# A change to a kernel

A Trainium2 kernel in raw Bass. Each change is traced through the code before it is run; then its result is given, and at the end why.

## The inputs

From the reference program:

~~~python
D_MODEL = 1024
BATCH = 1
SEQ = 256
DEPTH = 1
D_MIX = D_MODEL
D_LRU = D_MIX // 2
D_ATTN = D_MIX - D_LRU
N_LRU_BLOCKS = 8
LRU_BLOCK = D_LRU // N_LRU_BLOCKS
CONV_WIDTH = 4
LRU_C = 8.0
N_HEADS = 8
HEAD_DIM = D_ATTN // N_HEADS
MOBA_BLOCK = 256
MOBA_TOPK = 3
Q_CHUNK = 32
REL_BUCKETS = 32
REL_MAX_DIST = 128
N_GROUPS = 4
EXPERTS_PER_GROUP = 8
N_EXPERTS = N_GROUPS * EXPERTS_PER_GROUP
EXPERT_TOPK = 2
D_EXPERT = 256
MOE_ROWS = 128
LN_EPS = 1e-5
DEEPNORM_ALPHA = (2.0 * DEPTH) ** 0.25
DEEPNORM_BETA = (8.0 * DEPTH) ** -0.25
N_MOD = 6
D_IN_PROJ = 2 * D_LRU + 3 * D_ATTN
DEPTH_2 = 4
N_MIXERS = 3
N_SUB = 3
NORM_EPS = 1e-6
D_FF = 2816
MACARON_W = 0.5
N_A = (DEPTH_2 + 2) // 3
N_B = (DEPTH_2 + 1) // 3
N_C = DEPTH_2 // 3
N_A_VRES = max(N_A - 1, 0)
RW_HEAD = 64
RW_HEADS = D_MODEL // RW_HEAD
RW_DECAY_LORA = max(32, int(round(1.8 * D_MODEL ** 0.5 / 32)) * 32)
RW_AAA_LORA = max(32, int(round(1.8 * D_MODEL ** 0.5 / 32)) * 32)
RW_GN_EPS = 64e-5
MB_GROUPS = 8
def setup_inputs(seed=0):
    out = dict(first_inputs(seed))
    for name, value in second_inputs(seed + 1).items():
        if name != "x":
            out[name + "_2"] = value
    return out
def setup_inputs(seed=0):
    import zlib
    import numpy as np
    out = dict(_drawn_inputs(seed))
    spreads = {}
    factors = {'b_ada': 3.141,
     'conv_b': 7.651,
     'w_gate_a': 2.778,
     'b_gate_a': 8.0,
     'b_gate_x': 8.0,
     'norm_lru_g': 8.0,
     'norm_attn_g': 8.0,
     'b_router_group': 8.0,
     'b_router_expert': 26.595,
     'rw_w1_2': 8.0,
     'rw_w2_2': 8.0,
     'rw_a0_2': 6.151,
     'rw_k_k_2': 3.685,
     'rw_k_a_2': 3.339,
     'rw_ln_w_2': 5.434,
     'rw_ln_b_2': 8.0,
     'rw_v0_2': 64.0,
     'rw_v1_2': 21.52,
     'mb_conv_b_2': 7.457,
     'mb_D_2': 3.614,
     'mb_norm_g_2': 4.056,
     'sw_q_norm_2': 8.0,
     'sw_k_norm_2': 8.0,
     'sw_sinks_2': 64.0,
     'rw_v2_2': 8.0}
    for name, (base, spread) in spreads.items():
        noise = np.random.default_rng([zlib.crc32(name.encode()), seed]).standard_normal(out[name].shape)
        drawn = base * np.exp(spread * noise) if base else spread * noise
        out[name] = jnp.asarray(drawn.astype(out[name].dtype))
    for name, factor in factors.items():
        out[name] = (out[name] * factor).astype(out[name].dtype)
    return out
~~~

## The kernel

This version passes the check below. Parts that the changes do not touch are left out, as marked.

~~~python
from contextlib import ExitStack
import numpy as np
import concourse.bass as bass
from concourse import mybir
P = 128
SEQ = 256
D = 1024
KC = D // P
D_LRU, D_ATTN = 512, 512
HEADS_A, HEAD = 8, 64
REL_BUCKETS, REL_MAX_DIST = 32, 128
N_GROUPS, PER_GROUP = 4, 8
# ... lines 13 to 26 left out
LEVELS = 6
HALF = P // 2
# ... lines 29 to 47 left out
def expert_unit(w1, w3, w2):
    both = np.concatenate([w1, w3], axis=1)
# ... lines 50 to 218 left out
def const_plan():
    sizes = [("ident", P), ("ones", P), ("heads", P), ("below", HALF), ("above", LEVELS * HALF), ("strict", HALF), ("eye", HALF),
# ... lines 221 to 227 left out
def const_array():
# ... lines 229 to 234 left out
    put("ident", np.eye(P))
    put("ones", np.ones((P, P)))
    put("heads", (i[:, None] // HEAD == i[None, :] // HEAD).astype(np.float32))
    row, col = i[:, None] % HALF, np.arange(HALF)[None, :]
    above = []
    for level in range(LEVELS):
        half = 1 << level
        above.append((row // (2 * half) == col // (2 * half)) & (row % (2 * half) < half) & (col % (2 * half) >= half))
    put("below", ((row // 2 == col // 2) & (row % 2 == 1) & (col % 2 == 0)).astype(np.float32))
# ... lines 244 to 269 left out
        self.before = 0
# ... lines 271 to 276 left out
class Core:
    def __init__(self, nc, stream, cols_dram, consts_dram, place, fill):
# ... lines 279 to 311 left out
        self.psum = nc.alloc_psum_tensor("banks", [P, 8, 512], F32)
# ... lines 313 to 323 left out
    def const(self, name):
        at, n = const_plan()[0][name]
        return self.consts[:, at:at + n]
# ... lines 327 to 363 left out
    def used(self, pe, key, instruction, done=None):
# ... lines 365 to 370 left out
        elif last_of_unit:
            instruction.then_inc(self.freed.sem, self.freed.count(1))
    def project(self, pe, key, rhs, out, done=None, kcs=KC, m=P, arrived=None):
# ... lines 374 to 396 left out
def weight_parts(core, b, key, slots, kcs=KC):
# ... lines 398 to 404 left out
def project_split(core, pe, b, key, slots, x, out, done, kcs=KC):
# ... lines 406 to 412 left out
def project_first_pair(core, pe, keys, slots, x, bank, arrived, done, kcs=KC, per=1):
# ... lines 414 to 446 left out
    done = core.event("ada_step")
# ... lines 448 to 450 left out
def first_ada_stage(core, x_in, cent, squares):
# ... lines 452 to 456 left out
    bank = lambda h: core.psum[:, 4 + h % 4, :]
    with core.nc.Block() as block:
        x_loaded, consts_loaded, cols_loaded = (core.event(n) for n in ("x_loaded", "consts_loaded", "cols_loaded"))
        summed, mean_spread, centered, squared, square_sums, root_spread = (core.event(n) for n in (
            "x_summed", "x_spread", "centered", "squared", "square_sum", "spread"))
# ... lines 462 to 483 left out
        def _(act):
# ... lines 485 to 487 left out
            act.activation(core.zeros[:].rearrange("p (a t) -> p a t", t=P), core.const("zeros").unsqueeze(1).to_broadcast([P, 4, P]), ACT.Copy)
# ... lines 489 to 544 left out
def pair_sums(core, pool, squares, squared, paired, per=1, offset=0, pairs=KC // 2):
# ... lines 546 to 549 left out
def token_sums(core, pe, rows, bank, arrived, summed, n=KC, per=1, first=0):
    for c in range(first, first + n):
        if arrived and c % per == 0:
            pe.wait_ge(arrived.sem, arrived.at(c // per + 1))
        for t in range(2):
            last = pe.matmul(core.psum[:, bank + t, 0:1], rows[:, c, t * P:(t + 1) * P], core.const("ones")[:, 0:1],
                             start=(c == first), stop=(c == first + n - 1))
    last.then_inc(summed.sem, summed.count(1))
def paired_sums(core, pe, squares, bank, paired, squared, summed):
    ones = core.const("ones")[:, 0:1]
# ... lines 560 to 567 left out
def spread_tokens(core, pe, column, bank, spread, at=0):
    for t in range(2):
        last = pe.matmul(core.psum[:, bank, at + t * P:at + (t + 1) * P],
                         core.by_token[:, column + t:column + t + 1].to_broadcast([P, P]), core.const("ident"),
                         start=True, stop=True)
    last.then_inc(spread.sem, spread.count(1))
def sums_by_token(core, pe, rows, c, bank, heads):
    for t in range(2):
        at = t * heads + 2 * c
        last = pe.matmul(core.psum[:, bank, at:at + 2], rows[:, c, t * P:(t + 1) * P], core.const("heads")[:, 0:P:HEAD], start=True, stop=True)
    return last
def spread_by_token(core, pe, out, values, c, heads):
    for t in range(2):
        for half in range(2):
            at = t * heads + 2 * c + half
            last = pe.matmul(out[half * HEAD:(half + 1) * HEAD, t * P:(t + 1) * P], values[:, at:at + 1].to_broadcast([P, HEAD]),
                             core.const("ident"), start=True, stop=True)
    return last
def root_of_tokens(core, act, turn=0, n=2):
# ... lines 587 to 589 left out
def inverse_root_of_tokens(core, dve, bank, count, eps, turn=0, n=2):
# ... lines 591 to 599 left out
class NextNorm:
    def __init__(self, core, kind, squares, bank, eps=NORM_EPS, turn=0):
        self.core, self.kind, self.squares, self.bank, self.eps, self.turn = core, kind, squares, bank, eps, turn
        self.ready, self.squared, self.summed, self.spread = (core.event(n) for n in ("x_ready", "x_squared", "x_summed", "x_spread"))
# ... lines 604 to 607 left out
    def on_tensor(self, pe):
        core = self.core
        if self.kind == "mean":
# ... lines 611 to 613 left out
            spread_tokens(core, pe, 0, MEAN_BANK, self.spread)
        else:
# ... lines 616 to 618 left out
            spread_tokens(core, pe, 2, ROOT_BANK, self.spread)
# ... lines 620 to 649 left out
def center_stage(core, cent, squares, gain, shift, dst, pre=None, then=None):
    with core.nc.Block() as block:
        centered, squared, summed, spread, shifted = (
            core.event(n) for n in ("centered", "squared", "square_sum", "spread", "x_ready"))
        after = NextNorm(core, then, squares, 6, turn=1) if then else None
        center_paired = core.event("center_paired")
        @block.tensor
        def _(pe):
# ... lines 658 to 660 left out
            spread_tokens(core, pe, 2, ROOT_BANK, spread)
# ... lines 662 to 680 left out
        def _(dve):
# ... lines 682 to 687 left out
            dve.wait_ge(spread.sem, spread.at(1))
# ... lines 689 to 693 left out
def pair_norm_stage(core, rows, squares, gains):
    n = KC // 2
    with core.nc.Block() as block:
        squared, summed, spread = (core.event(x) for x in ("squared", "square_sum", "spread"))
        @block.tensor
        def _(pe):
# ... lines 700 to 703 left out
            for q in range(2):
                spread_tokens(core, pe, 2 + 2 * q, ROOT_BANK, spread, at=q * SEQ)
# ... lines 706 to 711 left out
        def _(dve):
            dve.wait_ge(summed.sem, summed.at(2))
            inverse_root_of_tokens(core, dve, 4, float(n * P), LN_EPS, n=4)
            dve.wait_ge(spread.sem, spread.at(2))
# ... lines 716 to 719 left out
def glu_stage(core, key, n, src, residual, ada=None, shift=None, early=0, pre=None, then=None, next_key=None, ahead=None):
# ... lines 721 to 727 left out
    after = NextNorm(core, then, core.buf(6), 0) if then else None
# ... lines 729 to 1025 left out
    core.split_early = len(ahead[0]) if ahead else 0
# ... lines 1027 to 1164 left out
        bank = lambda g: core.psum[:, 2 * g:2 * g + 2, :].rearrange("p b (c t) -> p (b c) t", t=SEQ)
# ... lines 1166 to 1217 left out
def attention_stage(core, heads, q, k, v, bias, out, s_buf, p_buf, pt_buf, sinks=None):
    scale = HEAD ** -0.5
    ident = core.const("ident")
    stat = lambda h, n: core.small[:, 64 + 16 * (h % 2) + 2 * n:64 + 16 * (h % 2) + 2 * n + 2]
    bank = lambda n, h: core.psum[:, 2 * n + h % 2, :].rearrange("p (a t) -> p a t", a=2)
    with core.nc.Block() as block:
# ... lines 1224 to 1226 left out
        def _(pe):
# ... lines 1228 to 1233 left out
            def turn(h):
# ... lines 1235 to 1237 left out
                for kt in range(2):
                    for t in range(2):
                        last = pe.transpose(bank(1, h)[:, kt, t * P:(t + 1) * P], p_buf(h)[:, t, kt * P:(kt + 1) * P], ident)
# ... lines 1241 to 1252 left out
            for h in range(heads):
                if h + 2 < heads:
# ... lines 1255 to 1258 left out
            attend(heads - 1)
        @block.vector
        def _(dve):
# ... lines 1262 to 1280 left out
            for h in range(heads):
                if h + 1 < heads:
# ... lines 1283 to 1285 left out
        def _(act):
# ... lines 1287 to 1306 left out
            for h in range(heads):
                if h + 1 < heads:
# ... lines 1309 to 1312 left out
            head_out(heads - 2)
            head_out(heads - 1)
# ... lines 1315 to 1317 left out
    after = NextNorm(core, "mean", None, 4)
# ... lines 1319 to 1353 left out
def output_stage(core, key, n, rows, high, low, slots, residual, pre, next_key=None):
    y = core.psum[:, 0:4, :].rearrange("p b (c t) -> p (b c) t", t=SEQ)
    after = NextNorm(core, "root", core.buf(9), 4)
# ... lines 1357 to 1410 left out
def moe_stage(core, u, residual, gate):
# ... lines 1412 to 1452 left out
    after = NextNorm(core, "mean", None, 0)
# ... lines 1454 to 1468 left out
    with nc.Block() as block:
        routed, softened, soft_in, chosen, ranked, placed, weighted, slot_gated, index_ready = (core.event(x) for x in (
            "routed", "softened", "soft_in", "gate_ready", "gate_turned", "gate_sb", "mixed", "evacuated", "gate_stored"))
        u_turned, tok_copied, gathered, y_copied, places_turned, places_copied, scattered, y_scaled = (core.event(x) for x in (
            "squared", "raw_copied", "projected", "centered", "padded", "norm_shifted", "square_sum", "scaled"))
# ... lines 1474 to 1488 left out
        def _(pe):
            ident, ones = core.const("ident"), core.const("ones")
            earlier = core.const("causal")[:, 0:P]
# ... lines 1492 to 1498 left out
            def turn_hidden(j):
# ... lines 1500 to 1502 left out
                for f in range(2):
                    last = pe.transpose(turned(j)[:, f * P:(f + 1) * P], hidden[j % 2][:, f * P:(f + 1) * P], ident)
# ... lines 1505 to 1542 left out
            def turn_places(w):
                if w < WINDOWS - 1:
                    pe.wait_ge(u_low.sem, u_low.at(2 * w + 4))
                for t in range(2):
                    last = pe.transpose(core.psum[:, 6, t * P:(t + 1) * P], places[:, w, t, :], ident)
# ... lines 1548 to 1571 left out
            for t in range(2):
                for c in range(KC):
                    last = pe.transpose(core.psum[:, 4 + 2 * t + c // 4, (c % 4) * P:(c % 4 + 1) * P], u[:, c, t * P:(t + 1) * P], ident)
# ... lines 1575 to 1853 left out
def window_projection_stage(core, rows, shift, qk, v_tok, squares, gains):
# ... lines 1855 to 1857 left out
    with core.nc.Block() as block:
        projected, u_high, u_low, v_high, v_low = (core.event(s) for s in ("projected", "u_high", "u_low", "v_high", "v_low"))
        squared, summed, scaled, rooted, inverse, spread = (
            core.event(s) for s in ("squared", "square_sum", "scaled", "rooted", "inverse", "spread"))
        heads = 24
        values = core.small[:, 256:256 + 2 * heads]
# ... lines 1864 to 1875 left out
        def _(pe):
            project_first_pair(core, pe, keys[0:2], slots, u, core.psum[:, 0, :], u_low, projected)
            def sums(g):
                pe.wait_ge(squared.sem, squared.at(g + 1))
                for c in (2 * g, 2 * g + 1):
                    last = sums_by_token(core, pe, squares, c, 0, heads)
                return last
            for b in range(2, 12):
                if b in (6, 8, 10):
                    sums(b // 2 - 3)
# ... lines 1886 to 1893 left out
            for g in (3, 4, 5):
                last = sums(g)
            last.then_inc(summed.sem, summed.count(1))
            pe.wait_ge(inverse.sem, inverse.at(1))
            for c in range(12):
                spread_by_token(core, pe, spread_bank(c), values, c, heads).then_inc(spread.sem, spread.count(1))
# ... lines 1900 to 1922 left out
        def _(dve):
# ... lines 1924 to 1939 left out
            dve.tensor_scalar(values, core.psum[:, 0, 0:2 * heads], 1.0 / HEAD, NORM_EPS, ALU.mult, ALU.add)\
# ... lines 1941 to 1943 left out
            for c in range(12):
                if c % 2 == 0:
                    dve.wait_ge(spread.sem, spread.at(c + 2))
# ... lines 1947 to 2128 left out
def sum_heads(core, pe, out, x):
    slide = core.const("slide")
# ... lines 2131 to 2134 left out
def spread_heads(core, pe, out, by_head):
    for h in range(RW_HEADS):
        base, c = HEAD * (h % 2), h // 2
        last = pe.matmul(out[base:base + HEAD, c * SEQ:(c + 1) * SEQ],
                         core.const("ident")[0:RW_HEADS, h:h + 1].to_broadcast([RW_HEADS, HEAD]), by_head, start=True, stop=True)
    return last
def rwkv_scale_stage(core, n, h, dx, x_w, x_g, x_a, r, k, v, lw, a, g):
# ... lines 2142 to 2151 left out
    with core.nc.Block() as block:
        names = ("raw_copied", "squared", "square_sum", "scaled", "rooted", "inverse", "spread", "bonus_in", "bonus_sums",
                 "w_ready", "centered", "k_mixed", "r_exp", "k_exp", "normed", "mixed", "projected", "a_projected",
                 "evacuated", "a_evacuated", "g_evacuated", "up_done", "narrow_ready", "padded", "v_first_stored")
        sig = {x: core.event(x) for x in names}
        def wait(eng, name, count):
            eng.wait_ge(sig[name].sem, sig[name].at(count))
# ... lines 2159 to 2169 left out
        def _(pool):
            pool.memset(narrow[32:HEAD, 1, :], 0.0)
            made(pool.memset(narrow[HEAD:P, 1, :], 0.0), "padded")
        @block.vector
        def _(dve):
# ... lines 2175 to 2184 left out
            for q in range(4):
                wait(dve, "evacuated", q + 1)
                for p in range(4 * q, 4 * q + 4):
                    last = dve.tensor_tensor_scan(by_chunk(lw)[:, p, :], core.const("ones"), by_chunk(lw)[:, p, :], 0.0, ALU.mult, ALU.add)
# ... lines 2189 to 2209 left out
            for q in range(4):
                wait(dve, "spread", q + 1)
# ... lines 2212 to 2225 left out
        def _(pe):
# ... lines 2227 to 2274 left out
            for c in range(KC):
                last = spread_by_token(core, pe, spread_bank(c // 2)[:, c % 2, :], values, c, RW_HEADS)
                if c % 2:
                    made(last, "spread")
            wait(pe, "narrow_ready", 4)
            wait(pe, "padded", 1)
# ... lines 2281 to 2284 left out
            for c in range(KC):
                last = pe.matmul(spread_bank(c // 2)[:, c % 2, :], core.const("heads"), bonus_in[:, c, :], start=True, stop=True)
# ... lines 2287 to 2333 left out
def rwkv_chunk_stage(core, r, k, v, a, b, squares, wides, tails, rest, centering):
# ... lines 2335 to 2342 left out
    t_, c_in = [piece(x, 0) for x in tails], [piece(x, 3) for x in tails]
# ... lines 2344 to 2348 left out
    bank = lambda q: core.psum[:, q, :]
    level_banks = lambda g: core.psum[:, 2 * g:2 * g + 2, :]
    banks = lambda g: core.psum[:, 4 + 2 * g:6 + 2 * g, :]
    zeros = core.zeros
    ident = core.const("ident")
    above = core.const("above").rearrange("p (l t) -> p l t", l=LEVELS)
    below, strict, eye = core.const("below"), core.const("strict"), core.const("eye")
    causal = core.const("causal").rearrange("p (a t) -> p a t", a=2)
    L = LEVELS - 1
    by_pair = lambda x: x.rearrange("p (c b) t -> p c b t", b=2)
# ... lines 2359 to 2361 left out
    pair_at = lambda h: slice((h // 2) * HEAD, (h // 2 + 1) * HEAD)
    second_at = lambda h: slice((h // 2 + 4) * HEAD, (h // 2 + 5) * HEAD)
    pairs_of = lambda x: x.rearrange("p b (c t) -> p c b t", c=4)
    first_half, second_half = slice(0, 4 * HEAD), slice(4 * HEAD, 8 * HEAD)
    turned_half = lambda h, half: other[half.start] if h % 2 else half
    both = range(2)
    with core.nc.Block() as block:
        names = ("padded", "ab_products", "ab_sb", "ba_products", "t_ready", "kb_turned", "kb_turned_sb", "turned", "turned_sb",
                 "k_products", "k_sb", "rb_products", "rb_sb", "level_mask", "level_x", "level_x_sb", "own_level_t", "level_t", "level_t_sb",
                 "c_sums", "c_sb", "u1_sums", "u1_sb", "carry_sums", "carry_sb", "u2_sums", "u2_sb",
                 "y_sums", "y_sb", "state_sums", "state_sb", "state_scaled")
        sig = {x: core.event(x) for x in names}
        wait = lambda eng, name, count: eng.wait_ge(sig[name].sem, sig[name].at(count))
        done = lambda instruction, name: instruction.then_inc(sig[name].sem, sig[name].count(1))
        through = lambda n, g: 2 * n + g + 1
        level_through = lambda n, g, level: 2 * (n * L + level - 1) + g + 1
        @block.tensor
        def _(pe):
            def rows(x, n, g, h, half=slice(0, P)):
                return x[HEAD * (h % 2):HEAD * (h % 2) + HEAD, 4 * g + h // 2, n * P + half.start:n * P + half.stop]
            def a_and_r(n, g, h):
                at = (4 * g + h // 2) * SEQ + n * P
                return core.bufs[HEAD * (h % 2):HEAD * (h % 2) + HEAD, 0:5:4, at:at + P]
            def products_ab(n, g):
                if n:
                    wait(pe, "rb_sb", through(n - 1, g))
                for h in range(8):
                    for half in blocks:
                        pe.matmul(banks(g)[half, h % 2, pair_at(h)], rows(b, n, g, h, half), rows(a, n, g, h, half), start=True, stop=True)
                    last = pe.matmul(banks(g)[lower, h % 2, second_at(h)], rows(b, n, g, h, lower), rows(a, n, g, h, upper),
# ... lines 2392 to 2400 stand in the diff
                done(last, "ba_products")
            def turn_k_and_b(n, g):
                if n:
                    wait(pe, "y_sb", through(n - 1, g))
                    wait(pe, "state_sb", through(n - 1, g))
                else:
                    wait(pe, "ab_sb", through(n, g))
                for q, x in enumerate((k, b)):
                    for c in range(4):
                        last = pe.transpose(banks(g)[:, q, c * P:(c + 1) * P], x[:, 4 * g + c, n * P:(n + 1) * P], ident)
                done(last, "kb_turned")
            def turn_v(n, g):
                wait(pe, "padded", 1)
                wait(pe, "kb_turned_sb", through(n, g))
                for c in range(4):
                    last = pe.matmul(banks(g)[:, 0, c * P:(c + 1) * P], v[:, 4 * g + c, n * P:(n + 1) * P], centering,
                                     start=True, stop=True)
                done(last, "turned")
            def products_with_k(n, g, part):
                if part == 0:
                    wait(pe, "turned_sb", through(n, g))
                else:
                    wait(pe, "k_sb", 4 * n + g + 1)
                for h in range(4 * part, 4 * part + 4):
                    at = (h // 2 - 2 * part) * SEQ
                    last = pe.matmul(banks(g)[:, h % 2, at:at + SEQ], rows(k, n, g, h), a_and_r(n, g, h), start=True, stop=True)
                done(last, "k_products")
            def products_rb(n, g):
                if n:
                    wait(pe, "u1_sb", through(n, g))
                else:
                    wait(pe, "k_sb", 4 * n + 2 + g + 1)
                for h in range(8):
                    last = pe.matmul(banks(g)[:, h % 2, (h // 2) * P:(h // 2 + 1) * P], rows(b, n, g, h), rows(r, n, g, h),
                                     start=True, stop=True)
                done(last, "rb_products")
            def c_products(n, g):
                if n:
# ... lines 2439 to 2445 stand in the diff
                        pe.matmul(banks(g)[:, parity, first_half], zeros[:, 0:P], zeros[:, first_half], start=True, stop=True)
                    for h in range(8):
                        pe.matmul(out(h), rows(a, n, g, h), scaled[HEAD * (h % 2):HEAD * (h % 2) + HEAD, 4 * g + h // 2, :],
                                  start=False, stop=False, skip_group_check=True)
                for h in range(8):
                    last = pe.matmul(out(h), ak_t[g][:, h, :], tok[g][:, 2, h // 2, (h % 2) * HEAD:(h % 2 + 1) * HEAD],
                                     start=not n, stop=True, skip_group_check=True)
                done(last, "c_sums")
            def u_products(n, g, part):
                if part == 0:
                    wait(pe, "c_sb", through(n, g))
                    wait(pe, "level_t_sb", level_through(n, g, L))
                else:
                    wait(pe, "carry_sb", through(n, g))
                half = blocks[part]
                for h in range(8):
                    at = turned_half(h, half)
                    last = pe.matmul(banks(g)[half, h % 2, pair_at(h)], tt[n][g][at, h, :], c_in[g][at, h, :], start=True, stop=True)
                done(last, ("u1_sums", "u2_sums")[part])
            def carry_products(n, g):
                wait(pe, "u1_sb", through(n, g))
                if n:
                    wait(pe, "rb_sb", through(n, g))
                for h in range(8):
                    last = pe.matmul(banks(g)[turned_half(h, upper), 0, h * HEAD:(h + 1) * HEAD], ab21[n][g][lower, h, :], u_[g][lower, h, :],
                                     start=True, stop=True)
                done(last, "carry_sums")
            def y_products(n, g):
                wait(pe, "u2_sb", through(n, g))
                wait(pe, "rb_sb", through(n, g))
                half = lambda h: slice((h % 2) * HEAD, (h % 2 + 1) * HEAD)
                out = lambda h: banks(g)[half(h), 0, (h // 2) * P:(h // 2 + 1) * P]
                if n:
                    pe.matmul(banks(g)[:, 0, :], zeros[:, 0:P], zeros[:], start=True, stop=True)
                    for h in range(8):
                        pe.matmul(out(h), scaled[half(h), 4 * g + h // 2, :], rows(r, n, g, h), start=False, stop=False,
                                  skip_group_check=True)
                for h in range(8):
                    pe.matmul(out(h), tok[g][:, 2, h // 2, half(h)], rk_t[g][:, h, :], start=not n, stop=False, skip_group_check=True)
                    last = pe.matmul(out(h), u_[g][:, h, :], rb_t[g][:, h, :], start=False, stop=True, skip_group_check=True)
                done(last, "y_sums")
            def state_products(n, g):
                for h in range(8):
                    base, half = HEAD * (h % 2), slice((h % 2) * HEAD, (h % 2 + 1) * HEAD)
                    out = banks(g)[base:base + HEAD, 1, pair_at(h)]
                    pe.matmul(out, tok[g][:, 0, h // 2, half], tok[g][:, 2, h // 2, half], start=True, stop=False)
                    last = pe.matmul(out, tok[g][:, 1, h // 2, half], u_[g][:, h, :], start=False, stop=True)
                done(last, "state_sums")
            def level_x(n, g, level):
                wait(pe, "level_mask", level_through(n, g, level))
                if level == 1:
                    wait(pe, "t_ready", through(n, g))
                if n or level > 1:
                    wait(pe, "level_t_sb", level_through(n, g, level) - 2)
                for h in range(8):
                    for half in blocks:
                        last = pe.matmul(level_banks(g)[turned_half(h, half), h % 2, pair_at(h)], masked[g][half, h, :], t_[g][half, h, :],
                                         start=True, stop=True)
                done(last, "level_x")
            def level_t(n, g, level):
                wait(pe, "level_x_sb", level_through(n, g, level))
                if level < L:
                    for h in range(8):
                        for half in blocks:
                            last = pe.matmul(level_banks(g)[turned_half(h, half), h % 2, pair_at(h)], tt[n][g][half, h, :], x_[g][half, h, :],
                                             start=True, stop=True)
                    done(last, "own_level_t")
                for parity in range(2):
                    if parity and level < L:
                        wait(pe, "own_level_t", 2 * (n * (L - 1) + level - 1) + g + 1)
                    for h in range(parity, 8, 2):
                        for half in blocks:
                            last = pe.matmul(level_banks(g)[half, parity, second_at(h)], x_[g][half, h, :], tt[n][g][half, h, :],
                                             start=True, stop=True)
# ... lines 2520 to 2544 stand in the diff
                u_products(1, g, 0)
            for g in both:
                products_rb(1, g)
            for g in both:
                carry_products(1, g)
            for g in both:
                u_products(1, g, 1)
            for g in both:
                y_products(1, g)
        @block.scalar
        def _(act):
# ... lines 2556 to 2558 left out
            def x_copies(n, level):
                for g in both:
                    if n or level > 1:
                        wait(act, "level_t", level_through(n, g, level) - 2)
                    copy(by_pair(x_[g]), pairs_of(level_banks(g)[:, :, first_half]), "level_x", level_through(n, g, level), "level_x_sb")
            def turned_copies(n):
                for g in both:
                    wait(act, "kb_turned", through(n, g))
                    act.activation(tok[g][:, 0, :, :].rearrange("p c m -> p (c m)"), banks(g)[:, 0, :], ACT.Copy)
                    done(act.activation(tok[g][:, 1, :, :].rearrange("p c m -> p (c m)"), banks(g)[:, 1, :], ACT.Copy), "kb_turned_sb")
            def v_copies(n):
                for g in both:
                    copy(tok[g][:, 2, :, :].rearrange("p c m -> p (c m)"), banks(g)[:, 0, :], "turned", through(n, g), "turned_sb")
            def c_copies(n):
                for g in both:
                    wait(act, "c_sums", through(n, g))
                    sums = pairs_of(banks(g)[:, :, first_half])
                    act.activation(by_pair(c_in[g])[:, :, 0, :], sums[:, :, 0, :], ACT.Copy)
                    act.activation(by_pair(c_in[g])[upper, :, 1, :], sums[lower, :, 1, :], ACT.Copy)
                    done(act.activation(by_pair(c_in[g])[lower, :, 1, :], sums[upper, :, 1, :], ACT.Copy), "c_sb")
            def u_copies(n, part):
                half = blocks[part]
                for g in both:
                    copy(by_pair(u_[g])[half, :, :, :], pairs_of(banks(g)[half, :, first_half]), ("u1_sums", "u2_sums")[part], through(n, g),
                         ("u1_sb", "u2_sb")[part])
            def y_copies(n):
                for g in both:
                    here = lambda x: x[:, 4 * g:4 * g + 4, n * P:(n + 1) * P]
                    y = banks(g)[:, 0, :].rearrange("p (c t) -> p c t", c=4)
# ... lines 2588 to 2607 stand in the diff
            u_copies(1, 0)
            u_copies(1, 1)
            y_copies(1)
        @block.gpsimd
        def _(pool):
            for n in range(2):
                for level in range(1, LEVELS):
                    for g in both:
                        if level == 1:
                            wait(pool, "ab_sb", through(n, g))
                        if n or level > 1:
                            wait(pool, "level_x", level_through(n, g, level) - 2)
                        done(pool.tensor_tensor(masked[g], ab_[g], above[:, level, :].unsqueeze(1).to_broadcast([P, 8, HALF]), ALU.mult),
                             "level_mask")
        @block.vector
        def _(dve):
            link = chain(core, dve, "dve")
            all8 = lambda m: m.unsqueeze(1).to_broadcast([P, 8, HALF])
            spread = lambda m: m.unsqueeze(1).unsqueeze(1).to_broadcast([m.shape[0], 4, 2, HALF])
            def ab_copies(n, g):
                wait(dve, "ab_products", through(n, g))
                if n:
                    wait(dve, "level_mask", level_through(n - 1, g, L))
                dve.tensor_tensor(by_pair(ab_[g]), pairs_of(banks(g)[:, :, first_half]), spread(strict), ALU.mult)
                done(dve.tensor_copy(by_pair(ab21[n][g])[lower, :, :, :], pairs_of(banks(g)[lower, :, second_half])), "ab_sb")
            def first_level(n, g):
                wait(dve, "ba_products", through(n, g))
# ... lines 2635 to 2642 stand in the diff
                    last = dve.tensor_tensor(by_pair(tt[n][g])[other[half.start], :, 1, :], by_pair(ab_[g])[half, :, 1, :],
                                             above[half, 0, :].unsqueeze(1).to_broadcast([HALF, 4, HALF]), ALU.mult)
                link(last)
                dve.tensor_tensor(t_[g], t_[g], all8(eye), ALU.add)
                done(dve.tensor_tensor(tt[n][g], tt[n][g], all8(eye), ALU.add), "t_ready")
            def k_copies(n, part):
                for g in both:
                    wait(dve, "k_products", 4 * n + 2 * part + g + 1)
                    heads = slice(4 * part, 4 * part + 4)
                    sums = banks(g).rearrange("p b (c a t) -> p c b a t", c=2, a=2)
                    for out, which in ((ak_t[g], 0), (rk_t[g], 1)):
                        last = dve.tensor_tensor(by_pair(out[:, heads, :]), sums[:, :, :, which, :],
                                                 causal[:, which, :].unsqueeze(1).unsqueeze(1).to_broadcast([P, 2, 2, P]), ALU.mult)
                    done(last, "k_sb")
            def rb_copies(n):
                for g in both:
                    wait(dve, "rb_products", through(n, g))
                    done(dve.tensor_tensor(by_pair(rb_t[g]), banks(g).rearrange("p b (c t) -> p c b t", c=4),
                                           causal[:, 1, :].unsqueeze(1).unsqueeze(1).to_broadcast([P, 4, 2, P]), ALU.mult), "rb_sb")
            def carries(n):
                for g in both:
                    wait(dve, "carry_sums", through(n, g))
                    wait(dve, "c_sb", through(n, g))
                    for parity, half in ((0, upper), (1, lower)):
                        to = by_pair(c_in[g])[half, :, parity, :]
                        last = dve.tensor_tensor(to, by_pair(eight(banks(g)[:, 0, :]))[half, :, parity, :], to, ALU.add)
                    done(last, "carry_sb")
            def level_sums(n, level):
                for g in both:
                    wait(dve, "level_t", level_through(n, g, level))
                    if level < L:
                        dve.tensor_tensor(by_pair(t_[g]), by_pair(t_[g]), pairs_of(level_banks(g)[:, :, first_half]), ALU.add)
                    done(dve.tensor_tensor(by_pair(tt[n][g]), by_pair(tt[n][g]), pairs_of(level_banks(g)[:, :, second_half]), ALU.add),
                         "level_t_sb")
            def states():
                for g in both:
                    wait(dve, "state_sums", g + 1)
                    for c in range(4):
                        at = 2 * (4 * g + c)
                        last = dve.tensor_scalar(state[:, 4 * g + c, :], banks(g)[:, 1, c * HEAD:(c + 1) * HEAD], e_end[:, at:at + 1],
                                                 None, ALU.mult)
                    done(last, "state_sb")
                for g in both:
                    wait(dve, "state_sb", g + 1)
                    for c in range(4):
# ... lines 2688 to 2714 stand in the diff
            k_copies(1, 1)
            rb_copies(1)
            carries(1)
    core.end_stage()
def rwkv_norm_stage(core, n, y, cent, squares, bonus, g, out, loads):
    values = core.small[:, 256:256 + 2 * RW_HEADS]
    pair = lambda x, q: x[:, 2 * q:2 * q + 2, :]
    with core.nc.Block() as block:
        summed, scaled, rooted, inverse, spread, bonus_ready, normed, added = (
            core.event(x) for x in ("square_sum", "scaled", "rooted", "inverse", "spread", "norm_shifted", "normed", "mixed"))
# ... lines 2725 to 2730 left out
        def _(pe):
# ... lines 2732 to 2735 left out
            for c in range(KC):
                spread_by_token(core, pe, root_bank(c), values, c, RW_HEADS).then_inc(spread.sem, spread.count(1))
# ... lines 2738 to 2749 left out
        def _(dve):
# ... lines 2751 to 2760 left out
            for c in range(KC):
                if c % 2 == 0:
                    dve.wait_ge(spread.sem, spread.at(c + 2))
# ... lines 2764 to 2783 left out
def mamba_projection_stage(core, rows, shift, z, xbc, raw, dt_raw):
# ... lines 2785 to 2789 left out
    with core.nc.Block() as block:
        projected, evacuated, padded, convolved, u_high, u_low, first_tap = (
            core.event(s) for s in ("projected", "evacuated", "padded", "convolved", "u_high", "u_low", "first_tap"))
# ... lines 2793 to 2814 left out
        def _(act):
# ... lines 2816 to 2832 left out
            for g in range(pairs):
# ... lines 2834 to 2840 left out
                if q == 0:
                    act.wait_ge(padded.sem, padded.at(1))
# ... lines 2843 to 2851 left out
        def _(dve):
# ... lines 2853 to 2855 left out
            last.then_inc(padded.sem, padded.count(1))
# ... lines 2857 to 2886 left out
def mamba_prepare_stage(core, x, b, x_tok, b_tok, work, dt_raw, acum, by_token):
# ... lines 2888 to 2891 left out
    ident = core.const("ident")
    with core.nc.Block() as block:
# ... lines 2894 to 2897 left out
        def _(pe):
            for n, (src, dst, ck, q) in enumerate(groups):
                if n >= 7:
                    pe.wait_ge(turned_sb.sem, turned_sb.at(n - 6))
                for c in range(4):
                    last = pe.transpose(core.psum[:, n % 7, c * P:(c + 1) * P], src[:, 4 * q + c, ck * P:(ck + 1) * P], ident)
                last.then_inc(turned.sem, turned.count(1))
            pe.wait_ge(dt_weight.sem, dt_weight.at(1))
            for n, (src, ck) in enumerate(((dt, 0), (dt, 1), (acum, 0), (acum, 1), (pos, 0))):
                last = pe.transpose(core.psum[:, 7, n * H:(n + 1) * H], src[:, ck * P:(ck + 1) * P], ident[0:H, 0:H])
# ... lines 2908 to 2921 left out
        def _(dve):
# ... lines 2923 to 2930 left out
            for ck in range(2):
                last = dve.tensor_tensor_scan(acum[:, ck * P:(ck + 1) * P], core.const("ones")[0:H, :], t[:, ck * P:(ck + 1) * P],
# ... lines 2933 to 2939 left out
def mamba_scan_stage(core, x, z, b, c_, x_tok, b_tok, acum, by_token, part, decay, row_part, state):
# ... lines 2941 to 2948 left out
    upto = core.const("causal")[:, P:2 * P]
    values = core.small[:, 256:256 + 2 * MB_GROUPS]
    with core.nc.Block() as block:
        gated, squared, summed, scaled, rooted, inverse, spread = (
            core.event(s) for s in ("evacuated", "squared", "square_sum", "scaled", "rooted", "inverse", "spread"))
# ... lines 2954 to 2959 left out
        def _(pe):
            def pairs_and_rows(g):
# ... lines 2962 to 2970 left out
                for h in range(4):
                    last = pe.matmul(rows[g % 2][:, h, :, :], core.const("ident")[0:H, 4 * g + h:4 * g + h + 1].to_broadcast([H, P]), acum,
                                     start=True, stop=True)
                last.then_inc(sig["row_sums"].sem, sig["row_sums"].count(1))
            def square_sums(g):
                pe.wait_ge(squared.sem, squared.at(g + 1))
                for t in range(2):
                    for c in (2 * g, 2 * g + 1):
                        last = pe.matmul(core.psum[:, 5, t * MB_GROUPS + g:t * MB_GROUPS + g + 1], z[:, c, t * P:(t + 1) * P],
                                         core.const("ones")[:, 0:1], start=(c == 2 * g), stop=(c == 2 * g + 1))
# ... lines 2981 to 3013 left out
            for g in range(MB_GROUPS):
                for t in range(2):
                    at = t * MB_GROUPS + g
                    last = pe.matmul(spread_bank(g)[:, t * P:(t + 1) * P], values[:, at:at + 1].to_broadcast([P, P]), core.const("ident"),
                                     start=True, stop=True)
                last.then_inc(spread.sem, spread.count(1))
# ... lines 3020 to 3050 left out
        def _(dve):
# ... lines 3052 to 3112 left out
            for c in range(2 * MB_GROUPS):
                if c % 4 == 0:
                    dve.wait_ge(spread.sem, spread.at(c // 2 + 2))
# ... lines 3116 to 3141 left out
def layer_ffn(core, i, s, early, next_key=None, ahead=None):
# ... lines 3143 to 3156 left out
    layer_ffn(core, i, 0, early=2 if i else 0, ahead=([(first, 0), (first, 1)], core.weight_slots(8)[0:2]))
    (rwkv, mamba, window_attention)[i % 3](core, i)
    layer_ffn(core, i, 1, early=0 if i % 3 == 1 else 3, next_key=f"ffn{i + 1}0" if i + 1 < DEPTH_2 else None)
def build(nc, place, fill, parts, stream, ada, c_rows, cols, consts, rel_bias, x_in, out):
    core = Core(nc, stream, cols, consts, place, fill)
    core.rel_bias, core.ada = rel_bias, ada
    core.c_rows = c_rows
    core.scratch = nc.dram_tensor("bias_rows", (P, HEADS_A, 2 * SEQ), F32, kind="Internal").ap()
    core.v_first = nc.dram_tensor("v_first", (P, KC, SEQ), F32, kind="Internal").ap()
    first_block(core, x_in)
    for i in range(DEPTH_2):
        if f"L{i}" in parts:
# ... lines 3169 to 3198 left out
~~~

## The check

Each version is built for the chip and then run in the instruction-level simulator with its race detector on. The run must end, and the outputs must be finite and agree with the reference within bounds. A version can fail by a data race, a semaphore race, a deadlock, NaN or inf, wrong values, a read of memory that it has not written, or a refusal by the build. The simulator fills memory that was never written with NaN and refuses most reads of bytes that still belong to an earlier tile.

## Change 1, to the kernel above

~~~diff
--- before.py
+++ after.py
@@ -2392,9 +2392,10 @@
                                      start=True, stop=True)
                 done(last, "ab_products")
             def products_ba(n, g):
-                out = banks(g) if n else level_banks(g)
+                out = level_banks(g)
                 if n:
-                    wait(pe, "ab_sb", through(n, g))
+                    wait(pe, "level_x_sb", level_through(n - 1, g, L))
+                    wait(pe, "level_t", level_through(n - 1, g, L))
                 for h in range(8):
                     for half in blocks:
                         last = pe.matmul(out[half, h % 2, pair_at(h)], rows(a, n, g, h, half), rows(b, n, g, h, half), start=True, stop=True)
@@ -2439,7 +2440,8 @@
                     wait(pe, "k_sb", 4 * n + 2 + g + 1)
                     wait(pe, "state_scaled", g + 1)
                 else:
-                    wait(pe, "t_ready", through(n + 1, g))
+                    wait(pe, "k_sb", 4 * n + 2 + g + 1)
+                    wait(pe, "ab_sb", through(n + 1, g))
                 out = lambda h: banks(g)[:, h % 2, pair_at(h)]
                 if n:
                     for parity in range(2):
@@ -2520,25 +2522,36 @@
                 done(last, "level_t")
             for g in both:
                 products_ab(0, g)
+            for g in both:
                 products_ba(0, g)
-            behind_x = ({1: turn_k_and_b, 2: lambda n, g: products_with_k(n, g, 0), 3: products_rb,
-                         4: lambda n, g: products_ab(n + 1, g), 5: lambda n, g: products_ba(n + 1, g)},
-                        {1: lambda n, g: c_products(n - 1, g), 2: lambda n, g: carry_products(n - 1, g), 3: lambda n, g: y_products(n - 1, g),
-                         4: turn_k_and_b, 5: lambda n, g: products_with_k(n, g, 0)})
-            behind_t = ({1: turn_v, 2: lambda n, g: products_with_k(n, g, 1)},
-                        {1: lambda n, g: u_products(n - 1, g, 0), 2: lambda n, g: u_products(n - 1, g, 1),
-                         3: lambda n, g: state_products(n - 1, g), 4: turn_v, 5: lambda n, g: products_with_k(n, g, 1)})
+            for g in both:
+                turn_k_and_b(0, g)
+            for g in both:
+                turn_v(0, g)
+            for g in both:
+                products_with_k(0, g, 0)
+            behind_x = ({1: lambda n, g: products_with_k(n, g, 1), 3: products_rb, 4: lambda n, g: products_ab(n + 1, g)},
+                        {1: lambda n, g: u_products(n - 1, g, 0), 2: lambda n, g: u_products(n - 1, g, 1), 3: lambda n, g: state_products(n - 1, g),
+                         4: turn_v, 5: lambda n, g: products_with_k(n, g, 1)})
+            behind_t = ({}, {1: lambda n, g: carry_products(n - 1, g), 2: lambda n, g: y_products(n - 1, g), 3: turn_k_and_b,
+                             4: lambda n, g: products_with_k(n, g, 0)})
             for n in range(2):
                 for level in range(1, LEVELS):
                     for g in both:
                         level_x(n, g, level)
-                    for g in both:
-                        behind_x[n][level](n, g)
+                    if level in behind_x[n]:
+                        for g in both:
+                            behind_x[n][level](n, g)
                     for g in both:
                         level_t(n, g, level)
                     if level in behind_t[n]:
                         for g in both:
                             behind_t[n][level](n, g)
+                if n == 0:
+                    for g in both:
+                        products_ba(1, g)
+                    for g in both:
+                        c_products(0, g)
             for g in both:
                 c_products(1, g)
             for g in both:
@@ -2588,20 +2601,19 @@
                     wait(act, "y_sums", through(n, g))
                     act.activation(here(squares), y, ACT.Square)
                     done(act.activation(here(r), y, ACT.Copy), "y_sb")
-            x_copies(0, 1)
             turned_copies(0)
             v_copies(0)
-            for level in range(2, LEVELS):
+            for level in range(1, LEVELS):
                 x_copies(0, level)
+            c_copies(0)
             x_copies(1, 1)
-            c_copies(0)
             u_copies(0, 0)
             x_copies(1, 2)
             u_copies(0, 1)
             x_copies(1, 3)
             y_copies(0)
+            turned_copies(1)
             x_copies(1, 4)
-            turned_copies(1)
             v_copies(1)
             x_copies(1, 5)
             c_copies(1)
@@ -2635,8 +2647,7 @@
                 wait(dve, "ab_sb", through(n, g))
                 if n:
                     wait(dve, "level_x", level_through(n - 1, g, L))
-                out = banks(g) if n else level_banks(g)
-                dve.tensor_tensor(by_pair(t_[g]), pairs_of(out[:, :, first_half]), spread(below), ALU.mult)
+                dve.tensor_tensor(by_pair(t_[g]), pairs_of(level_banks(g)[:, :, first_half]), spread(below), ALU.mult)
                 dve.tensor_tensor(by_pair(tt[n][g])[:, :, 0, :], by_pair(ab_[g])[:, :, 0, :],
                                   above[:, 0, :].unsqueeze(1).to_broadcast([P, 4, HALF]), ALU.mult)
                 for half in blocks:
@@ -2688,27 +2699,28 @@
                         at = 2 * (4 * g + c) + 1
                         last = dve.tensor_scalar(scaled[:, 4 * g + c, :], state[:, 4 * g + c, :], e_mid[:, at:at + 1], None, ALU.mult)
                     done(last, "state_scaled")
+            done(dve.scalar_tensor_tensor(centering, core.const("heads"), -1.0 / HEAD, ident, ALU.mult, ALU.add), "padded")
             for g in both:
                 ab_copies(0, g)
+            for g in both:
                 first_level(0, g)
-            done(dve.scalar_tensor_tensor(centering, core.const("heads"), -1.0 / HEAD, ident, ALU.mult, ALU.add), "padded")
+            k_copies(0, 0)
             level_sums(0, 1)
-            k_copies(0, 0)
+            k_copies(0, 1)
             level_sums(0, 2)
-            k_copies(0, 1)
+            level_sums(0, 3)
             rb_copies(0)
-            level_sums(0, 3)
+            level_sums(0, 4)
             for g in both:
                 ab_copies(1, g)
-            level_sums(0, 4)
             level_sums(0, 5)
             for g in both:
                 first_level(1, g)
             level_sums(1, 1)
             carries(0)
             level_sums(1, 2)
+            states()
             level_sums(1, 3)
-            states()
             level_sums(1, 4)
             k_copies(1, 0)
             level_sums(1, 5)
~~~

### Trace

1. Hunks in order.
 - `products_ba`: for n=1 the output moves from `banks(g)` (banks 4+2g, 5+2g) to `level_banks(g)` (banks 2g, 2g+1). The wait `ab_sb` becomes `level_x_sb` and `level_t` of (0,g,5).
 - `c_products`, n=0: the wait on `t_ready` of (1,g) becomes `k_sb` g+3 and `ab_sb` g+3.
 - Tensor schedule: turns and the first k products come before the levels; the `behind_x` and `behind_t` tables change; `products_ba(1,g)` and `c_products(0,g)` follow level 5 of n=0.
 - Scalar schedule: `turned_copies`, `v_copies`, `c_copies(0)` and `x_copies` reordered.
 - `first_level`: reads `level_banks(g)` for both n.
 - Vector schedule: `centering` first, `k_copies`, `rb_copies`, `ab_copies`, `states` reordered.

2. Start of n=0. Tensor: `products_ab(0,g)` into banks 4..7, `products_ba(0,g)` into banks 0..3, then `turn_k_and_b(0,g)` on `ab_sb` 1, 2. Vector does `centering` ("padded"=1), then both `ab_copies` ("ab_sb"=1, 2), then both `first_level`. Is there a cycle with turn_v? It needs `padded` 1 and `kb_turned_sb`, and Scalar begins with `turned_copies(0)`, then `v_copies(0)`. Neither waits for levels. It closes. `centering` reads only constants, and its one reader `turn_v` waits `padded`.

3. Levels of n=0. `products_with_k(0,g,0)` waits `turned_sb` g+1. `level_x(0,g,1)` waits `t_ready` g+1 and the mask. `products_with_k(0,g,1)` waits `k_sb` g+1, which `k_copies(0,0)` gives before `level_sums(0,1)`. At level 3 `products_rb(0,g)` waits `k_sb` 3, 4, given by `k_copies(0,1)` after `level_sums(0,1)`. At level 4 `products_ab(1,g)` waits `rb_sb` 1, 2; `rb_copies(0)` stands after `level_sums(0,3)` and before `level_sums(0,4)`, while `level_t(0,g,4)` stands after `products_ab(1,g)`. No cycle.

4. `ab_copies(1,g)` overwrites `ab_[g]`, which gpsimd reads for its masks. It waits `level_mask` of (0,g,5), values 9 and 10, so the last mask of n=0 has completed; the next mask waits `ab_sb` 3, 4. It closes.

5. `c_products(0,g)` writes `banks(g)[:, h % 2, pair_at(h)]`. Last users of these banks: `products_ab(1,g)`, read by `ab_copies(1,g)`. The wait `ab_sb` through(1,g) = 3, 4 covers both reads, since `done` sits on the second and the first goes ahead on the same strict queue. `ak_t` is covered by `k_sb`. As `products_ba(1,g)` no longer uses these banks, dropping `t_ready` costs nothing here.

6. n=1 trips. Tensor: `level_x(1,g,1)`, u part 0, `level_t(1,g,1)`, carry; `level_x(1,g,2)`, u part 1, `level_t(1,g,2)`, y; `level_x(1,g,3)`, state, `level_t(1,g,3)`, turn k and b; level 4: turn v, then k part 0; level 5: k part 1. Scalar: c, x1, u1, x2, u2, x3, y, turned, x4, v, x5. The wait of `u_products` part 0 on `c_sb` is met before x1. `carry` waits `u1_sb`, copied after x1, and it stands after `level_t(1,g,1)`, so no cycle. `turn_k_and_b(1,g)` waits `y_sb` and `state_sb`; Vector runs `states()` after `level_sums(1,2)`, and `state_products` stands after `level_x(1,g,3)`, which needs only that level sum. `turned_copies(1)` before x4 matches the turn after `level_t(1,g,3)`. `products_with_k(1,g,1)` needs `k_sb` 5, 6 from `k_copies(1,0)`, placed before `level_sums(1,5)`. No deadlock.

7. Reuse of tok: `turned_copies(1)` overwrites tok 0 and 1 after `kb_turned`, and `state_products(0,g)` precedes that on Tensor, whose matmuls complete in program order. `v_copies(1)` overwrites tok 2 after `turned`, later still than the y and state products. `k_copies(1,0)` overwrites `ak_t` and `rk_t` after `k_products` of n=1, behind `c_products(0,g)` and `y_products(0,g)`. All close.

8. The new place of `products_ba(1,g)`. It writes `out[half, h % 2, pair_at(h)]`, columns 0..255 of banks 2g and 2g+1, on both partition halves. Who used those banks last? `level_x(0,g,5)` wrote columns 0..255, read by `x_copies(0,5)`; the wait `level_x_sb` 9, 10 covers that. `level_t(0,g,5)` wrote `second_at(h)`, columns 256..511; the wait `level_t` 9, 10 covers the Tensor write.

9. Is there another reader? `level_sums(0,5)` on Vector does `wait(dve, "level_t", level_through(n, g, level))` with 9, 10 and then reads `pairs_of(level_banks(g)[:, :, second_half])`: columns 256..511 of the same two banks, all partitions. Its increment is `level_t_sb` 9, 10. `products_ba(1,g)` does not wait for `level_t_sb`. The value `level_t` = 9 releases both the Vector read and the Tensor write.

10. Does some other edge order them? For g=0, Tensor runs `level_t(0,0,5)`, `level_t(0,1,5)`, `products_ba(1,0)`. The waits in between are `level_x_sb` 9 and 10, from Scalar, whose `x_copies(0,5)` depends on `level_x(0,g,5)` and `level_t` of level 4, not on `level_sums(0,5)`. The first Tensor wait on `level_t_sb` 9, 10 is in `level_x(1,g,1)`, after both `products_ba(1,g)`. `c_products(0,g)` needs `ab_sb` 3, 4, but comes later on Tensor, and `ab_copies(1)` precedes `level_sums(0,5)` on Vector anyway. Nothing orders the pair.

11. Do disjoint columns excuse it? The Trainium skill's PSUM page says a Tensor write and a Vector read in one bank and one 32-partition quadrant at once raise PSUM_COLLISION, disjoint columns included, and that guarding must go by bank × quadrant. Here the bank and all four quadrants coincide. The old code kept `products_ba(1,g)` in other banks, and `level_x(1,g,1)` waits `level_t_sb` of (0,g,5) before writing these. The own-engine wait on `own_level_t` before the odd bank, between matmuls with disjoint columns, also fits bank-level tracking. The suspicion stands.

12. `first_level(1,g)` itself: it reads `level_banks(g)` after `ba_products` 3, 4; `level_x(1,g,1)` waits `t_ready` 3, 4. It writes `t_[g]` after `level_x` of (0,g,5). Values are right if no collision corrupts the read.

13. Weighing: dependencies, counts and data values close everywhere else. One unordered same-bank pair remains: `products_ba(1,g)` writing against `level_sums(0,5)` reading banks 2g, 2g+1. The bytes differ, so a failure needs bank-level detection, which the check names. The forecast is a PSUM bank conflict, with a pass possible if the accesses happen not to meet.

Verdict before the run: it fails with a data race (chance of passing: 33 in 100).

### Result

The version failed with a data race.

~~~text
PsumBankConflict: PSUM bank conflict (core 0): PE WRITE(banks) and the earlier DVE READ(banks) both use PSUM bank 0, partitions 0-31, and nothing orders them: the earlier instruction is DVE instruction #1171 and engine PE is only synchronized with DVE instructions through #1166.
Prior Instruction I-11239 : DVE TensorTensor wait:S[level_t]>=9 out=[dt.float32@ring_set+20992:[[24576, 128], [1, 512]]] in=[dt.float32@ring_set+20992:[[24576, 128], [1, 512]], dt.float32@banks_set+256:[[4096, 128], [64, 4], [512, 2], [1, 64]]] op=AluOpType.add  update:S[level_t_sb]++1
Current Instruction I-10107 :  PE Matmult wait:S[level_t]>=9 out=[dt.float32@banks_set:[[4096, 64], [1, 64]]] in=[dt.float32@bufs_set+16512:[[20480, 64], [1, 64]], dt.float32@bufs_set+128:[[20480, 64], [1, 64]]] start_tensor_calc=True stop_tensor_calc=True tile_size=(64, 64) tile_position=(0, 0) 
~~~

## Trying a fix

Steps 8 to 11 found it: PE's `products_ba(1,0)` write and DVE #1171's read both follow `level_t` >= 9 in bank 0, while PE is synchronized with DVE only through #1166. PE must wait for `level_t_sb` 9 and 10, after those reads; `level_t` then becomes redundant.

~~~diff
--- before.py
+++ after.py
@@ -2396,5 +2396,5 @@
                 if n:
                     wait(pe, "level_x_sb", level_through(n - 1, g, L))
-                    wait(pe, "level_t", level_through(n - 1, g, L))
+                    wait(pe, "level_t_sb", level_through(n - 1, g, L))
                 for h in range(8):
                     for half in blocks:
~~~

`level_t_sb` 9 + g comes after the Vector read of the same level banks, and that read follows `level_t`, so both accesses are ordered. Vector first needs `ab_products` 3 and 4, which Tensor issues at level 4, so no cycle appears. `x_copies(0,5)` keeps its own wait. The remaining risk is a conflict hidden elsewhere in the reordered schedule or in left-out buffer aliases; the recounted bank handoffs make a pass likely. Chance of passing: 88 in 100.

The patched version passed the check.

The run confirms the cure in the simulator; it was not run on a chip. `level_t_sb` 9 and 10 puts `products_ba(1, g)` behind the Vector reads and adds no further order on these banks. It gives up the overlap of those products with `level_sums(0, 5)` of the same g. Issuing `c_products(0, g)` first would not replace this wait: its waits on `k_sb` and `ab_sb` are met by Vector work that stands before `level_sums(0, 5)`. The change's other hunks passed only together with this patch.

## Why change 1 failed

Tensor writes and Vector reads must be ordered by PSUM bank and 32-partition quadrant, whatever the columns; that is the rule of the detector's message and of the Trainium skill's PSUM page. Before the change, `products_ba(1, g)` wrote `banks(g)` behind `ab_sb`, and `level_x(1, g, 1)` waited for `level_t_sb` before it wrote the level banks.

A run of the failing version on a chip could go wrong: the skill page reports the collision error and mostly wrong read data when such accesses overlap. Whether these two would overlap there is not run.

The trace in hindsight. Steps 9 to 11 decided it: `level_t` releases both sides, no `level_t_sb` wait lies between, and the bank and quadrants coincide.

Step 13 is false in "a pass possible if the accesses happen not to meet": the message objects because "nothing orders them", so the checker goes by ordering, and no wait in the code orders this pair. Its "bank-level detection, which the check names" is false too: the check names a data race and says nothing of banks, and the message shows that the detector goes by bank and partitions.

Step 11's reading of the `own_level_t` wait as a sign of bank-level tracking was a guess. The first result settles the doubt whether disjoint columns excuse the pair: they do not. It left open step 6's claim that there is no deadlock. The patched version ran to the end with one stronger wait and the same schedule, so that claim holds, and the check found no second fault behind the first.

To carry over. When a Tensor write is moved into PSUM banks that another stage still uses, list every access that another engine makes to any column of those banks in the same 32-partition quadrants, and check that some wait orders the write after that access has completed. A wait on the producer that released a reader orders nothing between the reader and the new write.
